# A change to a kernel

A Trainium2 kernel in raw Bass. Each change is traced through the code before it is run; then its result is given, and at the end why.

## The inputs

From the reference program:

~~~python
D_MODEL = 1024
BATCH = 1
SEQ = 1024
DEPTH = 2
DEC_BATCH = 8
DEC_SEQ = 4
PAST_LEN = 4096
PAGE_SIZE = 128
N_MIXERS = 2
N_ATTN_LAYERS = (DEPTH + 1) // 2
N_SSM_LAYERS = DEPTH // 2
N_HEADS = 8
Q_LORA = 384
KV_LORA = 256
QK_NOPE = 64
QK_ROPE = 32
QK_HEAD = QK_NOPE + QK_ROPE
V_HEAD = 64
ROPE_THETA = 10000.0
Q_BLOCK = 128
D_SSM = D_MODEL
SSM_GROUP = 16
N_GROUPS = D_SSM // SSM_GROUP
SSM_STATE = 64
DT_MIN = 0.001
DT_MAX = 0.1
D_FF = 2816
CONV_W = 3
NORM_EPS = 1e-6
kernel_name = 'mla_s5_convffn_hybrid_step'
~~~

The reference program's inputs, by name, type and shape:

~~~text
x_prompt: float32 [1, 1024, 1024]
x_sample: float32 [8, 4, 1024]
cache_ckv: float32 [1, 320, 128, 256]
cache_kpe: float32 [1, 320, 128, 32]
state_ssm_re: float32 [1, 8, 64, 64]
state_ssm_im: float32 [1, 8, 64, 64]
state_conv: float32 [2, 8, 2, 5632]
page_table: int32 [8, 32]
attn_norm: float32 [1, 1024]
attn_w_in: float32 [1, 1024, 672]
attn_q_lat_norm: float32 [1, 384]
attn_w_q_up: float32 [1, 384, 768]
attn_kv_lat_norm: float32 [1, 256]
attn_w_kv_up: float32 [1, 256, 1024]
attn_q_norm: float32 [1, 96]
attn_k_norm: float32 [1, 96]
attn_w_out: float32 [1, 512, 1024]
ssm_norm: float32 [1, 1024]
ssm_w_in: float32 [1, 1024, 1024]
ssm_log_dt: float32 [1, 64, 64]
ssm_a_re: float32 [1, 64, 64]
ssm_a_im: float32 [1, 64, 64]
ssm_b_re: float32 [1, 64, 64, 16]
ssm_b_im: float32 [1, 64, 64, 16]
ssm_c_re: float32 [1, 64, 16, 64]
ssm_c_im: float32 [1, 64, 16, 64]
ssm_d: float32 [1, 1024]
ssm_w_out: float32 [1, 1024, 2048]
ffn_norm: float32 [2, 1024]
ffn_w_up: float32 [2, 1024, 5632]
ffn_conv_w: float32 [2, 3, 5632]
ffn_conv_b: float32 [2, 5632]
ffn_w_down: float32 [2, 2816, 1024]
~~~

## The kernel

This version passes the check below. Parts that the changes do not touch are left out, as marked.

~~~python
import itertools
import math
from contextlib import ExitStack
import numpy as np
import concourse.bass as bass
from concourse import mybir
F32 = mybir.dt.float32
F32R = mybir.dt.float32r
I32 = mybir.dt.int32
ACT = mybir.ActivationFunctionType
ALU = mybir.AluOpType
AXX = mybir.AxisListType.X
P = 128
DM, KT = 1024, 8
TP, NSEQ, NDEC = 1024, 8, 4
TS = NSEQ * NDEC
T = TP + TS
# ... lines 18 to 20 left out
H, QL, KVL, NOPE, ROPE, VH = 8, 384, 256, 64, 32, 64
QKH = NOPE + ROPE
PROJ = QL + KVL + ROPE
SCALE = float(QKH) ** -0.5
PAST, PAGE = 4096, 128
NPAGE = PAST // PAGE
NEG = -1.0e30
NB = TP // P + 1
# ... lines 29 to 42 left out
def project(nc, io, resid, consts, keep):
    ident = consts["ident"]
    qT, kT, v_all, qT_s, kT_s, c_new = (keep[n] for n in ("qT", "kT", "v_all", "qT_s", "kT_s", "c_new"))
    with ExitStack() as ctx:
        def sb(name, shape, dt=F32):
            return ctx.enter_context(nc.sbuf_tensor("pj_" + name, shape, dt))
        def ps(name, shape):
            return ctx.enter_context(nc.psum_tensor("pj_" + name, shape, F32))
        def sem(name):
# ... lines 52 to 58 stand in the diff
        g_qk = sb("g_qk", [QKH, 3])
        rope = sb("rope", [P, NB, 2, ROPE])
        xb = sb("xb", [P, DM])
        junk = sb("junk", [P, 2 * H * QKH])
        junk_x = keep["o_all"][:, 0:2, :].rearrange("p a n -> p (a n)")
# ... lines 64 to 74 left out
        pj = ps("pj", [P, 2, 512])
        pq = ps("pq", [P, 2, 512])
# ... lines 77 to 92 left out
        x_stored = sem("x_stored")
        pj_done = sem("pj_done")
        pj_kept = sem("pj_kept")
# ... lines 96 to 104 left out
        qk_kept = sem("qk_kept")
# ... lines 106 to 108 left out
        h_ms = sem("h_ms")
        h_sd = sem("h_sd")
        h_done = sem("h_done")
# ... lines 112 to 117 stand in the diff
        block = ctx.enter_context(nc.Block())
        @block.sync
        def _(sp):
# ... lines 121 to 130 left out
            for part in range(4):
                k = slice(2 * part, 2 * part + 2)
                sp.dma_start(w_in[:, k, :], w_src[:, k, :]).then_inc(w_in_in[part], 16)
# ... lines 134 to 137 left out
            sp.dma_start(g_kv[:, :], io["attn_kv_lat_norm"].to_broadcast([P, KVL])).then_inc(wts_in, 16)
# ... lines 139 to 141 left out
            sp.dma_start(w_kv[:, :, :], io["attn_w_kv_up"][0].rearrange("(k p) n -> p k n", p=P)).then_inc(wkv_in, 16)
# ... lines 143 to 154 left out
            with nc.allow_non_contiguous_dma(reason="small gain vectors"):
                for n, src in enumerate((io["ffn_norm"][0:1], io["ffn_norm"][1:2], io["ssm_norm"])):
                    sp.dma_start(keep["gains"][:, n, :], src.rearrange("a (k p) -> p (a k)", p=P)).then_inc(s5_in, 16)
# ... lines 158 to 162 left out
        def _(pool):
            def step(b):
                n = rows_of(b)
                pool.wait_ge(x_kept, b + 1)
                nc.gpsimd.tensor_copy(resid[:, :, cols(b)], xT[:, :, 0:n]).then_inc(x_stored, 1)
# ... lines 168 to 177 left out
        def _(pe):
# ... lines 179 to 186 left out
            def latents(b):
                n = rows_of(b)
                pe.wait_ge(x_kept, b + 1)
                wait_at_least(pe, pj_kept, b)
# ... lines 191 to 206 left out
            def queries(b):
# ... lines 208 to 211 left out
                wait_at_least(pe, qk_kept, b)
# ... lines 213 to 217 left out
            def keys_values(b):
# ... lines 219 to 222 left out
                for h in range(2):
                    for k in range(2):
                        mm = nc.tensor.matmul(pkv[0:n, h, :], latT[:, 3 + k, 0:n], w_kv[:, k, h * 512:(h + 1) * 512],
                                              start=(k == 0), stop=(k == 1))
                mm.then_inc(kv_done, 1)
            def turn_heads(b, first, done):
                n = rows_of(b)
# ... lines 230 to 235 stand in the diff
                if in_range(i, 0, NB):
                    latents(i)
                ends = isinstance(i, int) and i == NB
                if ends:
# ... lines 240 to 246 left out
                if in_range(i, 1, NB) and not ends:
                    queries(i - 1)
                if in_range(i, 2, NB):
                    pe.wait_ge(q_kept, i - 1)
# ... lines 251 to 256 stand in the diff
            staged(pe, step, 3, NB - 2, NB + 2)
        @block.scalar
        def _(act):
# ... lines 260 to 264 left out
            def keep_xT(b):
# ... lines 266 to 268 left out
                wait_at_least(act, x_stored, b)
# ... lines 270 to 279 left out
            def keep_proj(b):
# ... lines 281 to 284 left out
                nc.scalar.activation(proj[0:n, :].rearrange("p (a n) -> p a n", a=2), pj[0:n, :, 0:PROJ // 2],
                                     ACT.Copy, scale=stat[0:n, 3:4]).then_inc(pj_kept, 1)
            def latent_squares(b):
                n = rows_of(b)
                act.wait_ge(pj_kept, b + 1)
# ... lines 290 to 296 left out
            def keep_qT(b):
                n = rows_of(b)
                act.wait_ge(q_turned, b + 1)
                dst = qT_s[:, :, :] if n == TS else qT[:, :, bass.ds(b * P, P)]
                nc.scalar.activation(dst, turn[0:QKH, :, 0:n], ACT.Copy, scale=g_qk[:, 2:3]).then_inc(q_kept, 1)
            def keep_qk(b):
# ... lines 303 to 305 left out
                nc.scalar.activation(qk[0:n, 0:H, :].rearrange("p (a h) d -> p a (h d)", a=2), pq[0:n, :, 0:QL], ACT.Copy)
                act.wait_ge(kv_done, b + 1)
                kv = pkv[0:n, :, :].rearrange("p a (h d) -> p (a h) d", h=4)
                nc.scalar.activation(qk[0:n, H:2 * H, 0:NOPE], kv[:, :, 0:NOPE], ACT.Copy).then_inc(qk_kept, 1)
            def head_squares(b):
                n = rows_of(b)
                act.wait_ge(qk_full, b + 1)
# ... lines 313 to 318 stand in the diff
                nc.scalar.activation(stat_qk[0:n, 1, :], stat_qk[0:n, 0, :], ACT.Sqrt).then_inc(h_sd, 1)
            def step(i):
# ... lines 321 to 329 left out
                    keep_qk(i - 1)
                if in_range(i, -1, NB):
# ... lines 332 to 337 stand in the diff
                    head_roots(i - 1)
                if in_range(i, -1, NB):
# ... lines 340 to 345 left out
        def _(dve):
            dve.wait_ge(g_x_in, 16)
            def scale_rows():
                for k in range(KT):
                    if k % 2 == 0:
                        dve.wait_ge(w_in_in[k // 2], 16)
                    nc.vector.tensor_scalar(w_in[:, k, :], w_in[:, k, :], g_x[:, k:k + 1], None, ALU.mult).then_inc(w_scaled, 1)
            def block_scale(b):
# ... lines 354 to 356 left out
                nc.vector.tensor_scalar(stat[0:n, 1:2], stat[0:n, 0:1], 1.0 / DM, EPS, ALU.mult, ALU.add).then_inc(x_ms, 1)
            def block_inverse(b):
                n = rows_of(b)
                dve.wait_ge(x_sd, b + 1)
                wait_at_least(dve, pj_kept, b)
                nc.vector.reciprocal(stat[0:n, 3:4], stat[0:n, 2:3]).then_inc(x_rs, 1)
            def norm_latents(b):
                n = rows_of(b)
                dve.wait_ge(l_sq, b + 1)
                nc.vector.tensor_scalar(stat[0:n, 6:8], stat[0:n, 4:6], EPS, None, ALU.add).then_inc(l_ms, 1)
                dve.wait_ge(l_sd, b + 1)
                nc.vector.reciprocal(stat[0:n, 10:12], stat[0:n, 8:10])
                dve.drain()
# ... lines 370 to 374 left out
                raw = proj[0:n, QL + KVL:]
# ... lines 376 to 380 left out
                dve.drain()
                nc.vector.tensor_tensor(kpe[0:n, 0, :], kpe[0:n, 1, :], kpe[0:n, 2, :], ALU.add).then_inc(l_done, 1)
                dve.drain()
                if n == TS:
                    nc.vector.tensor_copy(c_new[:, 0:KVL], lat[0:n, QL:])
            def keep_kT(b):
                n = rows_of(b)
                dve.wait_ge(k_turned, b + 1)
                dst = kT_s[:, :, :] if n == TS else kT[:, :, bass.ds(b * P, P)]
# ... lines 390 to 441 left out
def make_constants(nc, ctx):
    ident = ctx.enter_context(nc.sbuf_tensor("ident", [P, P], F32))
    ones = ctx.enter_context(nc.sbuf_tensor("ones", [P, P], F32))
# ... lines 445 to 500 left out
class Preparation:
    def __init__(self, nc, sb, sem, consts, early, bank):
        self.nc, self.consts, self.early, self.bank = nc, consts, early, bank
# ... lines 504 to 527 left out
    def on_tensor(self, pe):
        nc, ident = self.nc, self.consts["ident"]
# ... lines 530 to 541 left out
    def keep(self, act):
# ... lines 543 to 630 left out
    def phases(self, pool):
# ... lines 632 to 666 left out
        pool.drain()
        for n, count in ((1, 1), (2, 2), (4, 3)):
            grow(turn_a, 1, n, count)
    def aged_states(self, pool):
# ... lines 671 to 675 left out
        pool.sem_inc(self.prep_done, 1)
def attend_prompt(nc, io, consts, keep, o_all, prep_dram):
    ident, qT, kT, v_all = consts["ident"], keep["qT"], keep["kT"], keep["v_all"]
    NQ = TP // P
    with ExitStack() as ctx:
        def sb(name, shape, dt=F32):
            return ctx.enter_context(nc.sbuf_tensor("pa_" + name, shape, dt))
        def sem(name):
            return ctx.enter_context(nc.semaphore("pa_" + name))
# ... lines 685 to 687 left out
        mask = sb("mask", [P, P])
        top = sb("top", [P, 4])
        mass = sb("mass", [P, 4])
        inv = sb("inv", [P, 4])
        scores = ctx.enter_context(nc.psum_tensor("pa_scores", [P, 2, TP], F32))
        turn = ctx.enter_context(nc.psum_tensor("pa_turn", [P, 2, 4, P], F32))
        out = ctx.enter_context(nc.psum_tensor("pa_out", [P, 2, 512], F32))
        mask_clear = sem("mask_clear")
        mask_made = sem("mask_made")
# ... lines 697 to 699 left out
        p_done = sem("p_done")
        p_turned = sem("p_turned")
        pt_kept = sem("pt_kept")
# ... lines 703 to 708 stand in the diff
        prep = Preparation(nc, sb, sem, consts, EarlyInputs(o_all), scores)
# ... lines 710 to 716 stand in the diff
        def _(pool):
            nc.gpsimd.memset(mask[:, :], 0.0).then_inc(mask_clear, 1)
            pool.wait_ge(mask_clear, 1)
            nc.gpsimd.affine_select(out=mask[:, :], in_=mask[:, :], compare_op=ALU.is_ge, fill=NEG,
                                    base=0, pattern=[[-1, P]], channel_multiplier=1).then_inc(mask_made, 1)
# ... lines 722 to 736 left out
        def _(pe):
# ... lines 738 to 748 left out
            def turns(h, i):
                n = h * NQ + i
                pe.wait_ge(p_done, n + 1)
                for x, (j, m) in enumerate(groups[i]):
# ... lines 753 to 755 left out
                    for y in range(m):
                        mm = nc.tensor.transpose(turn[:, (before[i] + x) % 2, y, :], probs[:, i % 2, (j + y) * P:(j + y + 1) * P],
                                                 ident[:, :])
                    mm.then_inc(p_turned, 1)
            def values(h, i):
                n = h * NQ + i
                if not isinstance(n, int) or n >= 2:
                    pe.wait_ge(o_kept, n - 1)
                for x, (j, m) in enumerate(groups[i]):
                    pe.wait_ge(pt_kept, h * GT + before[i] + x + 1)
                    for y in range(m):
                        mm = nc.tensor.matmul(out[:, i % 2, 0:VH], probsT[:, i % 2, j + y, :],
# ... lines 768 to 776 stand in the diff
                        turns(*back(h, i, 1))
            prep.on_tensor(pe)
# ... lines 779 to 787 left out
        def _(dve):
            dve.wait_ge(mask_made, 1)
            def row_top(h, i):
# ... lines 791 to 794 left out
                dve.drain()
                nc.vector.tensor_reduce(top[:, 2 + i % 2:3 + i % 2], scores[:, i % 2, 0:(i + 1) * P], AXX, ALU.max)
                dve.drain()
# ... lines 798 to 808 left out
            def keep_out(h, i):
                n = h * NQ + i
                dve.wait_ge(p_done, n + 1)
                nc.vector.reciprocal(inv[:, i % 4:i % 4 + 1], mass[:, i % 4:i % 4 + 1]).then_inc(mass_done, 1)
                dve.drain()
                dve.wait_ge(o_done, n + 1)
                nc.vector.tensor_scalar(o_all[:, i, bass.ds(h * VH, VH)], out[:, i % 2, 0:VH],
                                        inv[:, i % 4:i % 4 + 1], None, ALU.mult).then_inc(o_kept, 1)
            def head(h, first):
                for i in range(NQ):
                    row_top(h, i)
                    if i > 0:
                        keep_probsT(h, i - 1)
                        if i > 1:
                            keep_out(h, i - 2)
                        elif not first:
                            keep_out(h - 1, NQ - 1)
                    elif not first:
# ... lines 827 to 832 stand in the diff
                head(hp * 2, False)
                head(hp * 2 + 1, False)
# ... lines 835 to 873 left out
def attend_cache(nc, io, consts, keep, o_new, w_out):
    ident, ones = consts["ident"], consts["ones"]
    qT_s, kT_s, c_new = keep["qT_s"], keep["kT_s"], keep["c_new"]
    QC = H * NDEC
    KK = KVL // P
    GP = 4
# ... lines 880 to 882 left out
    NS = P // QC
    HALF = H * NOPE // 2
    with ExitStack() as ctx:
        def sb(name, shape, dt=F32):
            return ctx.enter_context(nc.sbuf_tensor("ca_" + name, shape, dt))
        def ps(name, shape):
# ... lines 889 to 904 stand in the diff
        q_diag = keep["raw"][:, :].rearrange("p (b y c) -> p b y c", b=NSEQ, y=GP)
        mask = sb("mask", [TS, NSEQ, NDEC])
        s_new = sb("s_new", [TS, NSEQ, H, NDEC])
        cache = sb("cache", [P, 2, NPAGE, KVL + 1])
        kpe = sb("kpe", [P, RG, GP, ROPE])
        kpe_sq = sb("kpe_sq", [P, RG, GP, ROPE])
# ... lines 911 to 918 left out
        tops = sb("tops", [P, NG + 1, QC])
        scores = sb("scores", [P, 2, NPAGE + 1, QC])
        top = sb("top", [P, QC])
        top_row = sb("top_row", [QC, 1])
        top_diag = sb("top_diag", [QC, QC])
# ... lines 924 to 946 stand in the diff
        page_in = [sem(f"page_in{g}") for g in range(RG)]
        c_turned = sem("c_turned")
# ... lines 949 to 972 left out
        gather_made = sem("gather_made")
# ... lines 974 to 995 left out
        def behind(work, b, p):
            if p >= 2:
                work(b, p - 2)
            elif not isinstance(b, int) or b > 0:
                work(b - 1, NPAGE - 2 + p)
        def arrivals(b, p):
            return 32 * GP * (b * (NG // RG) + p // (GP * RG) + 1)
        def next_group(b, p):
            q = p - p % GP + GP
            return (b, q) if q < NPAGE else None if isinstance(b, int) and b == NSEQ - 1 else (b + 1, 0)
# ... lines 1006 to 1017 stand in the diff
                    sp.wait_ge(page_done, (g - RG + 1) * GP)
                    sp.wait_ge(kpe_sqd, g - RG + 1)
                    if p == 0:
                        sp.wait_ge(pages_free, (g - RG + 1) * GP)
                phys = sp.value_load(table[0:1, bass.ds(b * NPAGE + p, 1)], min_val=0, max_val=io["cache_ckv"].shape[1] - 1)
                at = p // GP % RG
                sp.dma_start(cache[:, b % 2, p, 0:KVL], io["cache_ckv"][0, phys]).then_inc(page_in[at], 16)
# ... lines 1025 to 1029 left out
        def _(pool):
# ... lines 1031 to 1036 left out
            nc.gpsimd.memset(c_new[:, KVL:], 1.0).then_inc(ones_set, 1)
            pool.wait_ge(ones_set, 1)
            nc.gpsimd.affine_select(out=mask[:, :, :], in_=mask[:, :, :], compare_op=ALU.is_ge, fill=NEG,
                                    base=0, pattern=[[-NDEC, NSEQ], [0, NDEC]], channel_multiplier=1).then_inc(mask_made, 1)
            pool.wait_ge(mask_made, 1)
            nc.gpsimd.affine_select(out=mask[:, :, :], in_=mask[:, :, :], compare_op=ALU.is_ge, fill=NEG,
                                    base=0, pattern=[[NDEC, NSEQ], [1, NDEC]], channel_multiplier=-1).then_inc(mask_made, 1)
# ... lines 1044 to 1048 left out
                    if not isinstance(g, int) or g >= RG:
                        pool.wait_ge(kpe_ss, g - RG + 1)
                    nc.gpsimd.tensor_tensor(kpe_sq[:, at, :, :], kpe[:, at, :, :], kpe[:, at, :, :], ALU.mult).then_inc(kpe_sqd, 1)
# ... lines 1052 to 1073 stand in the diff
                    pe.wait_ge(page_in[p // GP % RG], arrivals(b, p))
                if not isinstance(n, int) or n >= 2:
                    pe.wait_ge(cl_done, n - 1)
                for k in range(KK):
                    mm = nc.tensor.transpose(tc[:, p % 2, k * P:(k + 1) * P],
                                             cache[:, b % 2, p, k * P:(k + 1) * P], ident[:, :])
                mm.then_inc(c_turned, 1)
            def turn_kpe(b, p):
# ... lines 1082 to 1086 left out
                nc.tensor.transpose(tk, kpe[:, at, :, :].rearrange("p y d -> p (y d)"), ident[:, :]).then_inc(kpe_turned, 1)
# ... lines 1088 to 1092 left out
            def page(b, p):
                n = b * NPAGE + p
                ahead = (b, p + 1) if p + 1 < NPAGE else None if isinstance(b, int) and b == NSEQ - 1 else (b + 1, 0)
                if ahead:
                    turn_page(*ahead)
                pe.wait_ge(cl_done, n + 1)
                if not isinstance(n, int) or n >= 2:
# ... lines 1100 to 1105 stand in the diff
                for x, (c, wa, wb) in enumerate(split):
                    for k in range(KK):
                        nc.tensor.matmul(kn[:, p % 2, 0, 0:HALF], c[:, p % 2, k * P:(k + 1) * P], wa[:, k, :],
                                         start=(x == 0 and k == 0), stop=(x == 2 and k == KK - 1))
                        mm = nc.tensor.matmul(kn[:, p % 2, 1, 0:HALF + QC], c[:, p % 2, k * P:(k + 1) * P], wb[:, s, k, :],
                                              start=(x == 0 and k == 0), stop=(x == 2 and k == KK - 1))
# ... lines 1112 to 1117 left out
            def turn_top(b):
                if in_range(b, 1, NSEQ):
# ... lines 1120 to 1122 left out
                    nc.tensor.transpose(misc[0:QC, 0:P], top[:, :], ident[:, :]).then_inc(top_turned, 1)
            def spread_top(b):
                if in_range(b, 1, NSEQ):
                    pe.wait_ge(diag_done, b)
                    nc.tensor.matmul(misc[:, 0:QC], ones[0:QC, :], top_diag[:, :], start=True, stop=True).then_inc(top_spread, 1)
            def values(b):
                if in_range(b, 1, NSEQ):
# ... lines 1130 to 1134 left out
                    mm.then_inc(pages_free, NPAGE)
                    mm = nc.tensor.matmul(misc[0:QC, 0:KVL + 1], probs[0:TS, NPAGE, :], c_new[:, :], start=False, stop=True)
                    mm.then_inc(pv_done, 1)
            def sum_mass(b):
                if in_range(b, 2, NSEQ):
                    pe.wait_ge(gather_made, 1)
# ... lines 1141 to 1143 left out
            def turn_mean(b):
                if in_range(b, 2, NSEQ):
                    pe.wait_ge(mean_done, b - 1)
                    for k in range(KK):
                        mm = nc.tensor.matmul(misc[:, k * QC:(k + 1) * QC], part[:, k * P:(k + 1) * P], gather[:, 0, :], start=True, stop=True)
# ... lines 1149 to 1155 stand in the diff
            sequences(pe, step)
            pe.wait_ge(mean_kept, NSEQ)
            for h in range(H):
                for k in range(KK):
                    mm = nc.tensor.matmul(kn[0:TS, 0, 0, h * VH:(h + 1) * VH], mean_cT[:, k, h, :, :].rearrange("p b t -> p (b t)"),
                                          w_kv[:, k, h, NOPE:], start=(k == 0), stop=(k == KK - 1))
# ... lines 1162 to 1179 stand in the diff
                if not isinstance(n, int) or n >= 2:
                    act.wait_ge(page_done, n - 1)
                nc.scalar.activation(cT_hi[:, p % 2, :], tc[:, p % 2, 0:KVL], ACT.Copy).then_inc(ch_done, 1)
            def squares(b, p):
                n = b * NPAGE + p
# ... lines 1185 to 1187 left out
                nc.scalar.activation(sq[:, p % 2, :].rearrange("p (a c) -> p a c", a=2), kn[:, p % 2, :, 0:HALF], ACT.Square).then_inc(sq_done, 1)
# ... lines 1189 to 1206 left out
            act.wait_ge(ones_set, 1)
            keep_kpeT(0, 0)
            def root(b, g):
                act.wait_ge(ms_done, b * NG + g + 1)
                nc.scalar.activation(rms[:, 1, g % 2, :, :], rms[:, 0, g % 2, :, :], ACT.Sqrt, scale=1.0 / QKH, bias=eps[:, 0:1]).then_inc(sd_done, 1)
# ... lines 1212 to 1234 left out
        @block.vector
        def _(dve):
# ... lines 1237 to 1242 stand in the diff
            for s in range(2):
                for k in range(KK):
# ... lines 1245 to 1274 stand in the diff
                nc.vector.tensor_copy(wb_hi[:, b % 2, :, HALF:], qc[:, :, b, :]).then_inc(q_put, 1)
                nc.vector.tensor_tensor(wb_lo[:, b % 2, :, HALF:], qc[:, :, b, :], qc_hi[:, :, b, :], ALU.subtract).then_inc(q_put, 1)
            def lo(b, p):
                n = b * NPAGE + p
# ... lines 1279 to 1281 left out
                nc.vector.tensor_tensor(cT_lo[:, p % 2, :], tc[:, p % 2, 0:KVL], cT_hi[:, p % 2, :], ALU.subtract).then_inc(cl_done, 1)
            def sums(b, p):
# ... lines 1284 to 1288 left out
                nc.vector.tensor_tensor(cur, cur, kn[:, p % 2, 1, HALF:HALF + QC], ALU.add).then_inc(s_kept, 1)
                nc.vector.tensor_reduce(ssum[:, b % 2, p, :], sq[:, p % 2, :].rearrange("p (h d) -> p h d", h=H),
                                        AXX, ALU.add).then_inc(ss_done, 1)
                if p % GP == 0:
                    dve.wait_ge(kpe_sqd, g + 1)
                    nc.vector.tensor_reduce(ssum_pe[:, b % 2, p:p + GP], kpe_sq[:, p // GP % RG, :, :], AXX, ALU.add).then_inc(kpe_ss, 1)
# ... lines 1295 to 1303 left out
            def group_square(b, g):
                own = slice(g * GP, (g + 1) * GP)
                dve.drain()
                nc.vector.tensor_tensor(rms[:, 0, g % 2, :, :], ssum[:, b % 2, own, :],
                                        ssum_pe[:, b % 2, own].unsqueeze(2).to_broadcast([P, GP, H]), ALU.add).then_inc(ms_done, 1)
            def scale_group(b, g):
                dve.wait_ge(sd_done, b * NG + g + 1)
                nc.vector.reciprocal(rms[:, 2, g % 2, :, :], rms[:, 1, g % 2, :, :])
                dve.drain()
# ... lines 1313 to 1315 left out
                dve.drain()
# ... lines 1317 to 1376 left out
        mm = nc.tensor.matmul(out[0:n, b:b + 1], squares[:, b * P:b * P + n], ones[:, 0:1], start=True, stop=True)
# ... lines 1378 to 1382 left out
        mm = nc.tensor.matmul(out[c], ones[0:n, :], diagonals[0:n, TOKENS[c]], start=True, stop=True)
    return mm
BLOCKS = ((slice(0, P), slice(0, NB - 1)), (slice(0, TS), slice(NB - 1, NB)))
def add_attention(nc, io, consts, resid, o_all, o_new, inv, raw, w):
    ident = consts["ident"]
    KO = H * VH // P
    with ExitStack() as ctx:
        def sb(name, shape, dt=F32):
            return ctx.enter_context(nc.sbuf_tensor("ao_" + name, shape, dt))
        def sem(name):
            return ctx.enter_context(nc.semaphore("ao_" + name))
# ... lines 1394 to 1475 left out
NPAIR = NT // GJ
NDP = KT * NCH
def ffn(nc, io, consts, resid, shared, layer, sum_after):
    ident = consts["ident"]
    inv, h_hi, h_lo, wd = shared["inv"], shared["h_hi"], shared["h_lo"], shared["raw"]
# ... lines 1481 to 1483 left out
    with ExitStack() as ctx:
        def sb(name, shape, dt=F32):
            return ctx.enter_context(nc.sbuf_tensor(pre + name, shape, dt))
        def sem(name):
            return ctx.enter_context(nc.semaphore(pre + name))
# ... lines 1489 to 1567 left out
        def _(sp):
# ... lines 1569 to 1602 left out
            for n in range(NSEQ + 1):
                sp.wait_ge(last_kept, n // 4 + 1)
                dst = io["new_conv_prompt"][layer] if n == 0 else io["new_conv_sample"][layer, n - 1]
# ... lines 1606 to 1787 left out
        def _(dve):
            def low_up(j, half):
                n = j * 2 + half
                dve.wait_ge(wu_hi_done, n + 1)
                raw = first_raw if isinstance(n, int) and n == 0 else wu[:, half, :, :]
# ... lines 1793 to 1811 left out
                    nc.vector.tensor_tensor(diagonals[:, 0:TP].rearrange("p (b q) -> p b q", q=P), consts["ident"][:, :].unsqueeze(1).to_broadcast(shape),
                                            column[:, 1, 0:NB - 1].unsqueeze(2).to_broadcast(shape), ALU.mult).then_inc(diag_set, 1)
                    nc.vector.tensor_scalar(diagonals[0:TS, TP:], consts["ident"][0:TS, 0:TS], column[0:TS, 1, NB - 1:], None, ALU.mult).then_inc(diag_set, 1)
# ... lines 1815 to 1878 left out
            def add(g, x):
# ... lines 1880 to 1903 left out
            def step(g):
# ... lines 1905 to 1907 left out
                ends = isinstance(g, int) and g == NPAIR - 1
# ... lines 1909 to 1939 left out
def write_out(nc, io, consts, resid):
    ident = consts["ident"]
    with ExitStack() as ctx:
        def sem(name):
            return ctx.enter_context(nc.semaphore("wo_" + name))
# ... lines 1945 to 1961 left out
        def keep(eng, copy, b):
# ... lines 1963 to 1976 left out
        def _(sp):
            for b in range(NB):
                n = n_of(b)
                sp.wait_ge(kept[b % 2], b // 2 + 1)
                dst = io["y_sample"] if n == TS else io["y_prompt"][b * P:(b + 1) * P, :]
# ... lines 1982 to 1986 left out
GPB = 3
def s5_layer(nc, io, consts, resid, shared, prep_dram):
    ident = consts["ident"]
# ... lines 1990 to 1992 left out
    inv, h_hi, h_lo, gain = shared["inv"], shared["h_hi"], shared["h_lo"], shared["gains"][:, 2, :]
    raw = shared["raw"]
    w = raw[:, :].rearrange("p (k q) -> p k q", k=KT)
    with ExitStack() as ctx:
        def sb(name, shape, dt=F32):
            return ctx.enter_context(nc.sbuf_tensor("sm_" + name, shape, dt))
        def ps(name, shape):
            return ctx.enter_context(nc.psum_tensor("sm_" + name, shape, F32))
        def sem(name):
            return ctx.enter_context(nc.semaphore("sm_" + name))
# ... lines 2003 to 2029 left out
        def carve(shape):
            n = int(np.prod(shape))
            first = next(at)
# ... lines 2033 to 2037 left out
        both = carve([2, PK, L, GC])
# ... lines 2039 to 2056 left out
        w_in = sem("w_in")
# ... lines 2058 to 2124 left out
        def place(x, a):
            bank, col = (wide[:, a, :], x) if x < GPB else (corner, a)
# ... lines 2127 to 2132 left out
        def _(sp):
# ... lines 2134 to 2160 left out
            def load_u(m):
# ... lines 2162 to 2167 left out
                dst = u[m % 2]
# ... lines 2169 to 2221 left out
            for n in range(2):
                dst = io[("new_ssm_re_sample", "new_ssm_im_sample")[n]][0].rearrange(pairs_of, a=2)
                for half in range(2):
                    sp.dma_start(dst[half * P:(half + 1) * P, :], s_nat[:, n, half, :]).then_inc(stored, 16)
                dst = io[("new_ssm_re_prompt", "new_ssm_im_prompt")[n]][0, 0].rearrange("(x a) p -> x (a p)", a=2)
# ... lines 2227 to 2438 left out
        def _(act):
# ... lines 2440 to 2486 left out
            def gelu(m):
                if m >= 2:
                    act.wait_ge(y_out[m % 2], 16 * Y_SENDS * (m // 2))
                for b in range(Y_PARTS):
                    own = slice(b, 2 * GPB, 2) if b < 2 else slice(2 * GPB, GK)
                    n = GPB if b < 2 else 2
                    bank = (wide[:, 0, :], wide[:, 1, :], corner)[b]
# ... lines 2494 to 2573 left out
        def _(dve):
# ... lines 2575 to 2696 left out
            for m in range(KT):
                if m + 1 < KT:
                    low(KT + 2 * m + 2)
                if m >= 2:
# ... lines 2701 to 2703 left out
                    nc.vector.tensor_tensor(inv[:, :], u_sq[0] if m == 2 else inv[:, :], u_sq[(m - 1) % 2], ALU.add).then_inc(summed, 1)
# ... lines 2705 to 2716 left out
                nc.vector.tensor_tensor(cur, cur, prod[:, TP:].rearrange("p (t b) -> p t b", b=NSEQ), ALU.add).then_inc(added, 1)
                if m + 1 < KT:
                    low(KT + 2 * m + 3)
def build(nc, io):
# ... lines 2721 to 2726 left out
    with ExitStack() as ctx:
        def sb(name, shape, stack=ctx, dt=F32):
            return stack.enter_context(nc.sbuf_tensor(name, shape, dt))
        consts = make_constants(nc, ctx)
        resid = sb("resid", [P, KT, T])
        inv = sb("inv", [P, T])
        gains = sb("gains", [P, 3, KT])
        raw = sb("raw", [P, DM])
        prep_dram = nc.dram_tensor("s5_prep", [P, PREP], F32, kind="Internal").ap()
        with ExitStack() as mixer:
            keep = {"gains": gains, "inv": inv, "raw": raw, "qT_s": sb("qT_s", [QKH, H, TS], mixer), "kT_s": sb("kT_s", [QKH, H, TS], mixer),
# ... lines 2738 to 2743 stand in the diff
                keep["v_all"] = sb("v_all", [P, TP // P, H * VH], prompt)
                project(nc, io, resid, consts, keep)
                attend_prompt(nc, io, consts, keep, o_all, prep_dram)
            w_out = sb("w_out", [P, H * VH // P, DM], mixer)
            attend_cache(nc, io, consts, keep, o_new, w_out)
            add_attention(nc, io, consts, resid, o_all, o_new, inv, raw, w_out)
        clear_semaphores()
        shared = {"inv": inv, "gains": gains, "h_hi": sb("h_hi", [P, KT, T], dt=F32R), "h_lo": sb("h_lo", [P, KT, T], dt=F32R),
# ... lines 2752 to 2757 left out
def rope_table():
# ... lines 2759 to 2762 left out
    inv = (np.float32(10000.0) ** (-np.arange(half, dtype=np.float32) * np.float32(2.0 / ROPE))).astype(np.float32)
    ang = (pos[..., None] * inv).astype(np.float32)
    cos, sin = np.cos(ang), np.sin(ang)
    table = np.stack([np.concatenate([cos, cos], -1), np.concatenate([-sin, sin], -1)], 2)
# ... lines 2767 to 2782 left out
    io = {}
    for name, value in arrays.items():
        io[name] = nc.dram_tensor(name, value.shape, mybir.dt.from_np(value.dtype), kind="ExternalInput").ap()
    for name, shape in outputs.items():
        io[name] = nc.dram_tensor(name, shape, F32, kind="ExternalOutput").ap()
# ... lines 2788 to 2793 left out
        io[name] = io[name].rearrange(view)
# ... lines 2795 to 2799 left out
~~~

## The check

Each version is built for the chip and then run in the instruction-level simulator with its race detector on. The run must end, and the outputs must be finite and agree with the reference within bounds. A version can fail by a data race, a semaphore race, a deadlock, NaN or inf, wrong values, a read of memory that it has not written, or a refusal by the build. The simulator fills memory that was never written with NaN and refuses most reads of bytes that still belong to an earlier tile. The race detector takes semaphore waits and drains, with what follows from them, as order. Queue order serves between TensorE's matmuls and transposes, except in the row-tile case below; on another engine it does not order a compute instruction's write after an earlier compute instruction's read, whatever the distance. It also counts as data races, when nothing orders them, two engines on one PSUM bank and 32-partition quadrant, reads included; two matmuls from different row tiles of one tiling mode into one bank and quadrant; and two Pool instructions in which different Q7 cores both read or both write the same 16 partitions, the cores being counted from each operand's start partition. A wait on an engine's compute instruction covers its earlier compute instructions. Most reads of SBUF or PSUM bytes last written under another tensor's name are refused, padding included.

## Change 1, to the kernel above

~~~diff
--- before.py
+++ after.py
@@ -52,7 +52,7 @@
             return ctx.enter_context(nc.semaphore("pj_" + name))
         w_in = sb("w_in", [P, KT, PROJ])
         w_q = sb("w_q", [P, QL // P, H * QKH])
-        w_kv = sb("w_kv", [P, KVL // P, H * (NOPE + VH)])
+        w_kv = keep["w_kv"]
         g_x = sb("g_x", [P, KT])
         g_q = sb("g_q", [P, QL // P])
         g_kv = sb("g_kv", [P, KVL])
@@ -112,6 +112,8 @@
         q_turned = sem("q_turned")
         q_kept = sem("q_kept")
         k_turned = sem("k_turned")
+        wk_turned = sem("wk_turned")
+        wk_kept = sem("wk_kept")
         k_kept = sem("k_kept")
         def cols(b):
             return slice(TP, T) if isinstance(b, int) and b == NB - 1 else bass.ds(b * P, P)
@@ -230,6 +232,15 @@
                 for h in range(H):
                     mm = nc.tensor.transpose(turn[0:QKH, h, 0:n], qk[0:n, first + h, :], ident[0:n, 0:n])
                 mm.then_inc(done, 1)
+            def turn_key_weights():
+                heads = w_kv[:, :, :].rearrange("p k (h d) -> p k h d", h=H)
+                pe.wait_ge(pj_kept, NB)
+                for k, bank in enumerate((pj, pq)):
+                    if k == 1:
+                        pe.wait_ge(qk_kept, NB)
+                    for h in range(H):
+                        mm = nc.tensor.transpose(bank[0:NOPE, h // 4, (h % 4) * P:(h % 4 + 1) * P], heads[:, k, h, 0:NOPE], ident[:, :])
+                    mm.then_inc(wk_turned, 1)
             def step(i):
                 if in_range(i, 1, NB):
                     turn_latents(i - 1, 1 if in_range(i, 0, NB) else 0)
@@ -251,6 +262,8 @@
                     turn_heads(i - 2, H, k_turned)
                 if in_range(i, 1, NB) and not ends:
                     keys_values(i - 1)
+                if ends:
+                    turn_key_weights()
                 if in_range(i, -1, NB):
                     turn_x(i + 1)
             turn_x(0)
@@ -313,6 +326,11 @@
                 wait_at_least(act, h_ms, b)
                 nc.scalar.activation(junk[0:n, :], qk[0:n, :, :].rearrange("p h d -> p (h d)"), ACT.Square,
                                      scale=float(QKH) ** -0.5).then_inc(h_sq, 1)
+            def keep_key_weights():
+                act.wait_ge(x_stored, NB)
+                for k, (dst, bank) in enumerate(zip(keep["wkT"], (pj, pq))):
+                    act.wait_ge(wk_turned, k + 1)
+                    nc.scalar.activation(dst[0:NOPE, 0:H * P].rearrange("p (a n) -> p a n", a=2), bank[0:NOPE, :, :], ACT.Copy).then_inc(wk_kept, 1)
             def head_roots(b):
                 n = rows_of(b)
                 act.wait_ge(h_ms, b + 1)
@@ -332,6 +350,8 @@
                     keep_xT(i + 1)
                 if in_range(i, 1, NB):
                     head_squares(i - 1)
+                if isinstance(i, int) and i == NB:
+                    keep_key_weights()
                 if in_range(i, -1, NB):
                     squares(i + 1)
                 if in_range(i, 1, NB):
@@ -703,6 +723,11 @@
         mass_done = sem("mass_done")
         o_done = sem("o_done")
         o_kept = sem("o_kept")
+        tab_in = sem("tab_in")
+        qc_done = sem("qc_done")
+        qc_kept = sem("qc_kept")
+        qT_s, qc = keep["qT_s"], keep["qc"]
+        KK = KVL // P
         groups = [[(j, min(4, i + 1 - j)) for j in range(0, i + 1, 4)] for i in range(NQ)]
         before = [sum(len(g) for g in groups[:i]) for i in range(NQ)]
         GT = sum(len(g) for g in groups)
@@ -710,7 +735,9 @@
         block = ctx.enter_context(nc.Block())
         @block.sync
         def _(sp):
+            sp.dma_start(keep["table"][:, :], io["page_table"]).then_inc(tab_in, 16)
             prep.on_sync(sp, io, prep_dram)
+            sp.wait_ge(tab_in, 16)
         def back(h, i, d):
             return (h, i - d) if i >= d else (h - 1, i - d + NQ)
         @block.gpsimd
@@ -768,9 +795,16 @@
                                               v_all[:, j + y, bass.ds(h * VH, VH)],
                                               start=(j + y == 0), stop=(j + y == i))
                 mm.then_inc(o_done, 1)
+            def cached_queries(k):
+                for h in range(H):
+                    mm = nc.tensor.matmul(out[:, k, VH + h * TS:VH + (h + 1) * TS], keep["wkT"][k][0:NOPE, h * P:(h + 1) * P],
+                                          qT_s[0:NOPE, h, :], start=True, stop=True)
+                mm.then_inc(qc_done, 1)
             def head(h, half, first):
                 for i in range(NQ):
                     score(h, half, i)
+                    if first and i < KK:
+                        cached_queries(i)
                     if i > 1 or not first:
                         values(*back(h, i, 2))
                     if i > 0 or not first:
@@ -827,6 +861,10 @@
                         keep_probsT(h - 1, NQ - 1)
                         keep_out(h - 1, NQ - 2)
             head(0, True)
+            dve.wait_ge(qc_done, KK)
+            for k in range(KK):
+                nc.vector.tensor_copy(qc[:, k, :, :].rearrange("p b (h t) -> p b h t", h=H),
+                                      out[:, k, VH:VH + H * TS].rearrange("p (h b t) -> p b h t", h=H, b=NSEQ)).then_inc(qc_kept, 1)
             head(1, False)
             prep.inverse(dve)
             with dve.Fori(1, H // 2) as hp:
@@ -889,16 +927,15 @@
             return ctx.enter_context(nc.psum_tensor("ca_" + name, shape, F32))
         def sem(name):
             return ctx.enter_context(nc.semaphore("ca_" + name))
-        table = sb("table", [1, NSEQ * NPAGE], I32)
-        w_kv = sb("w_kv", [P, KK, H, NOPE + VH])
+        table = keep["table"]
+        w_kv = keep["w_kv"][:, :, :].rearrange("p k (h d) -> p k h d", h=H)
         wa_hi = sb("wa_hi", [P, KK, HALF], F32R)
         wa_lo = sb("wa_lo", [P, KK, HALF], F32R)
         wb_hi = sb("wb_hi", [P, 2, KK, HALF + QC], F32R)
         wb_lo = sb("wb_lo", [P, 2, KK, HALF + QC], F32R)
         shared = sb("shared", [P, H * KVL])
-        wkT = shared[0:NOPE, :].rearrange("p (h c) -> p h c", h=H)
         probs = shared[:, 0:(NPAGE + 1) * QC].rearrange("p (n c) -> p n c", c=QC)
-        qc = sb("qc", [P, KK, NSEQ, QC])
+        qc = keep["qc"]
         qc_hi = sb("qc_hi", [P, KK, NSEQ, QC], F32R)
         q_rope = sb("q_rope", [P, NSEQ, QC])
         q_rep = sb("q_rep", [P, NSEQ, QC])
@@ -924,23 +961,18 @@
         inv_mass = sb("inv_mass", [P, 1])
         part = sb("part", [P, KVL + 1])
         mean_cT = keep["inv"][:, 0:KK * H * TS].rearrange("p (k h b t) -> p k h b t", k=KK, h=H, b=NSEQ)
-        gather = keep["inv"][:, KK * H * TS:KK * H * TS + P].rearrange("p (s c) -> p s c", c=QC)
+        gather = sb("gather", [P, NS, QC])
         tc = ps("tc", [P, 2, 512])
         kn = ps("kn", [P, 2, 2, 512])
         rope_bank = ps("rope_bank", [P, 512])
         tk, sr = rope_bank[:, 0:P], rope_bank[:, P:2 * P]
         misc = ps("misc", [P, 512])
-        tab_in = sem("tab_in")
         w_out_in = sem("w_out_in")
-        w_in = sem("w_in")
         ones_set = sem("ones_set")
         mask_made = sem("mask_made")
         rope_put = sem("rope_put")
         rope_rep = sem("rope_rep")
         wk_split = sem("wk_split")
-        wk_turned = sem("wk_turned")
-        wkT_kept = sem("wkT_kept")
-        qc_done = sem("qc_done")
         qc_kept = sem("qc_kept")
         ready = sem("ready")
         new_done = sem("new_done")
@@ -1006,12 +1038,6 @@
         block = ctx.enter_context(nc.Block())
         @block.sync
         def _(sp):
-            sp.dma_start(table[:, :], io["page_table"]).then_inc(tab_in, 16)
-            sp.dma_start(w_kv[:, :, :, :], io["attn_w_kv_up"][0].rearrange("(k p) (h d) -> p k h d", p=P, h=H)).then_inc(w_in, 16)
-            sp.wait_ge(rope_put, 1)
-            for y in range(GP):
-                sp.dma_start(q_rep[y * ROPE:(y + 1) * ROPE, :, :], q_rope[NOPE:QKH, :, :]).then_inc(rope_rep, 16)
-            sp.wait_ge(tab_in, 16)
             def page(b, p):
                 g = b * NG + p // GP
                 if p % GP == 0 and (not isinstance(g, int) or g >= RG):
@@ -1052,22 +1078,9 @@
             sequences(pool, lambda b: stream(b, page, {}))
         @block.tensor
         def _(pe):
-            pe.wait_ge(w_in, 16)
-            for h in range(H):
-                for k in range(KK):
-                    mm = nc.tensor.transpose(kn[0:NOPE, k, h // 4, (h % 4) * P:(h % 4 + 1) * P], w_kv[:, k, h, 0:NOPE], ident[:, :])
-            mm.then_inc(wk_turned, 1)
-            pe.wait_ge(wkT_kept, 2)
-            for h in range(H):
-                for k in range(KK):
-                    mm = nc.tensor.matmul(misc[:, (k * H + h) * TS:(k * H + h + 1) * TS], wkT[:, h, k * P:(k + 1) * P],
-                                          qT_s[0:NOPE, h, :], start=True, stop=True)
-            mm.then_inc(qc_done, 1)
             for h in range(H):
                 mm = nc.tensor.matmul(rope_bank[0:TS, h * TS:(h + 1) * TS], kT_s[:, h, :], qT_s[:, h, :], start=True, stop=True)
             mm.then_inc(new_done, 1)
-            pe.wait_ge(ready, GP + 1)
-            pe.wait_ge(wk_split, 4)
             def turn_page(b, p):
                 n = b * NPAGE + p
                 if p % GP == 0:
@@ -1100,6 +1113,8 @@
                     pe.wait_ge(sq_done, n - 1)
                     pe.wait_ge(s_kept, n - 1)
                 if p == 0:
+                    if isinstance(b, int) and b == 0:
+                        pe.wait_ge(wk_split, 4)
                     pe.wait_ge(q_put, 2 * (b + 1))
                 s = b % 2
                 split = ((cT_hi, wa_hi, wb_hi), (cT_hi, wa_lo, wb_lo), (cT_lo, wa_hi, wb_hi))
@@ -1149,7 +1164,9 @@
                     mm.then_inc(mean_turned, 1)
             pe.sem_inc(pages_free, NPAGE - (RG - 1) * GP)
             turn_page(0, 0)
+            pe.wait_ge(ready, 1)
             turn_kpe(0, 0)
+            pe.wait_ge(ready, 1 + GP)
             rope_scores(0, 0)
             def step(b):
                 stream(b, page, {3: sum_mass, 5: turn_mean, 8: turn_top, 11: spread_top, 20: values})
@@ -1162,18 +1179,15 @@
             mm.then_inc(o_done, 1)
         @block.scalar
         def _(act):
-            act.wait_ge(w_in, 16)
+            act.wait_ge(rope_put, 1)
+            for y in range(GP):
+                act.dma_start(q_rep[y * ROPE:(y + 1) * ROPE, :, :], q_rope[NOPE:QKH, :, :]).then_inc(rope_rep, 16)
+            nc.scalar.activation(qc_hi[:, :, :, :], qc, ACT.Copy).then_inc(qc_kept, 1)
             nc.scalar.activation(wa_hi[:, :, :].rearrange("p k (h d) -> p k h d", h=H // 2), kh[:, :, 0:H // 2, :], ACT.Copy).then_inc(wk_split, 1)
             for s in range(2):
                 for k in range(KK):
                     copied = nc.scalar.activation(wb_hi[:, s, k, 0:HALF].rearrange("p (h d) -> p h d", h=H // 2), kh[:, k, H // 2:, :], ACT.Copy)
             copied.then_inc(wk_split, 1)
-            act.wait_ge(wk_turned, 1)
-            for k in range(KK):
-                nc.scalar.activation(wkT[:, :, k * P:(k + 1) * P].rearrange("p (a h) c -> p a h c", a=2),
-                                     kn[0:NOPE, k, :, :].rearrange("p a (h c) -> p a h c", h=4), ACT.Copy).then_inc(wkT_kept, 1)
-            act.wait_ge(qc_kept, 1)
-            nc.scalar.activation(qc_hi[:, :, :, :], qc[:, :, :, :], ACT.Copy).then_inc(qc_kept, 1)
             def hi(b, p):
                 n = b * NPAGE + p
                 act.wait_ge(c_turned, n + 1)
@@ -1237,6 +1251,23 @@
             half = slice(NOPE, QKH)
             nc.vector.tensor_copy(q_rope[half, :, :].rearrange("p b (h t) -> p b h t", h=H),
                                   qT_s[half, :, :].rearrange("p h (b t) -> p b h t", b=NSEQ)).then_inc(rope_put, 1)
+            nc.vector.tensor_tensor(gather[:, 0, :], ident[:, 0:QC], ident[:, QC:2 * QC], ALU.add)
+            for g in range(2, NS):
+                dve.drain()
+                nc.vector.tensor_tensor(gather[:, 0, :], gather[:, 0, :], ident[:, g * QC:(g + 1) * QC], ALU.add)
+            dve.drain()
+            for g in range(1, NS):
+                copied = nc.vector.tensor_copy(gather[:, g, :], gather[:, 0, :])
+            copied.then_inc(gather_made, 1)
+            dve.wait_ge(new_done, 1)
+            dve.wait_ge(mask_made, 2)
+            nc.vector.tensor_tensor(s_new[:, :, :, :].rearrange("p b h t -> p h b t"),
+                                    rope_bank[0:TS, 0:H * TS].rearrange("p (h b t) -> p h b t", h=H, b=NSEQ),
+                                    mask[:, :, :].unsqueeze(1).to_broadcast([TS, H, NSEQ, NDEC]), ALU.add).then_inc(ready, 1)
+            dve.wait_ge(ones_set, 1)
+            dve.wait_ge(rope_rep, 16 * GP)
+            for y in range(GP):
+                nc.vector.tensor_copy(q_diag[y * ROPE:(y + 1) * ROPE, :, y, :], q_rep[y * ROPE:(y + 1) * ROPE, :, :]).then_inc(ready, 1)
             dve.wait_ge(wk_split, 2)
             nc.vector.tensor_tensor(wa_lo[:, :, :].rearrange("p k (h d) -> p k h d", h=H // 2), kh[:, :, 0:H // 2, :],
                                     wa_hi[:, :, :].rearrange("p k (h d) -> p k h d", h=H // 2), ALU.subtract).then_inc(wk_split, 1)
@@ -1245,30 +1276,7 @@
                     split = nc.vector.tensor_tensor(wb_lo[:, s, k, 0:HALF].rearrange("p (h d) -> p h d", h=H // 2), kh[:, k, H // 2:, :],
                                                     wb_hi[:, s, k, 0:HALF].rearrange("p (h d) -> p h d", h=H // 2), ALU.subtract)
             split.then_inc(wk_split, 1)
-            dve.wait_ge(qc_done, 1)
-            for k in range(KK):
-                nc.vector.tensor_copy(qc[:, k, :, :].rearrange("p b (h t) -> p b h t", h=H),
-                                      misc[:, k * H * TS:(k + 1) * H * TS].rearrange("p (h b t) -> p b h t", h=H, b=NSEQ))
-            dve.drain()
-            dve.sem_inc(qc_kept, 1)
-            dve.wait_ge(qc_kept, 2)
-            dve.wait_ge(new_done, 1)
-            dve.wait_ge(mask_made, 2)
-            nc.vector.tensor_tensor(s_new[:, :, :, :].rearrange("p b h t -> p h b t"),
-                                    rope_bank[0:TS, 0:H * TS].rearrange("p (h b t) -> p h b t", h=H, b=NSEQ),
-                                    mask[:, :, :].unsqueeze(1).to_broadcast([TS, H, NSEQ, NDEC]), ALU.add).then_inc(ready, 1)
-            dve.wait_ge(ones_set, 1)
-            nc.vector.tensor_tensor(gather[:, 0, :], ident[:, 0:QC], ident[:, QC:2 * QC], ALU.add)
-            for g in range(2, NS):
-                dve.drain()
-                nc.vector.tensor_tensor(gather[:, 0, :], gather[:, 0, :], ident[:, g * QC:(g + 1) * QC], ALU.add)
-            dve.drain()
-            for g in range(1, NS):
-                copied = nc.vector.tensor_copy(gather[:, g, :], gather[:, 0, :])
-            copied.then_inc(gather_made, 1)
-            dve.wait_ge(rope_rep, 16 * GP)
-            for y in range(GP):
-                nc.vector.tensor_copy(q_diag[y * ROPE:(y + 1) * ROPE, :, y, :], q_rep[y * ROPE:(y + 1) * ROPE, :, :]).then_inc(ready, 1)
+            dve.wait_ge(qc_kept, 1)
             def put_queries(b):
                 if not isinstance(b, int) or b >= 2:
                     dve.wait_ge(page_done, (b - 1) * NPAGE)
@@ -2738,6 +2746,10 @@
                     "c_new": sb("c_new", [TS, KVL + 1], mixer)}
             o_all = keep["o_all"] = sb("o_all", [P, TP // P, H * VH], mixer)
             o_new = sb("o_new", [TS, H * VH], mixer)
+            keep["w_kv"] = sb("w_kv", [P, KVL // P, H * (NOPE + VH)], mixer)
+            keep["table"] = o_new[0:1, 0:NSEQ * NPAGE].bitcast(I32)
+            keep["wkT"] = (raw, inv)
+            keep["qc"] = inv[:, KVL // P * H * TS:2 * (KVL // P) * H * TS].rearrange("p (k b c) -> p k b c", k=KVL // P, b=NSEQ)
             with ExitStack() as prompt:
                 keep["qT"] = sb("qT", [QKH, H, TP], prompt)
                 keep["kT"] = sb("kT", [QKH, H, TP], prompt)
~~~

### Trace

1. Hunks in order.
- `project`: `w_kv` becomes `keep["w_kv"]`; new semaphores `wk_turned`, `wk_kept`.
- PE `turn_key_weights` writes 8 transposes into `pj`, then 8 into `pq`, at step NB.
- ACT `keep_key_weights` copies those banks to `raw[0:64, 0:1024]` and `inv[0:64, 0:1024]`.
- `attend_prompt`: semaphores `tab_in`, `qc_done`, `qc_kept`; SP loads the table into a view of `o_new`.
- PE `cached_queries(k)` writes `out[:, k, 64:320]` in head 0 at i = 0 and 1.
- DVE copies `out` banks 0 and 1 to `qc` (`inv[:, 512:1024]`) between `head(0, True)` and `head(1, False)`.
- `attend_cache`: buffers replaced, `gather` becomes its own tensor, the preamble is cut, and the `q_rep` DMAs move to ACT.
- PE waits on `wk_split` and `ready` move; the DVE preamble is reordered.
- `build`: `w_kv` is held in `mixer`, with the views for `table`, `wkT` and `qc`.

2. `turn_key_weights`: each source is `heads[:, k, h, 0:NOPE]`, [128, 64], so the result is [64, 128]. For h = 7 it lands in `bank[0:64, 1, 384:512]`, inside [P, 2, 512]. NB = 9. `pe.wait_ge(pj_kept, NB)` puts it after ACT's last `keep_proj`, and `pe.wait_ge(qk_kept, NB)` after ACT's last read of `pq`. Both banks are free by those waits.

3. Can ACT and PE block each other at i = 9? PE reaches the transposes after `pe.wait_ge(q_kept, i - 1)`, value 8, which needs `keep_qT(7)`. ACT runs `keep_qk(8)`, `head_squares(8)`, then `keep_key_weights`. Where `keep_qT` is called is left out. Lines 321 to 329, before `keep_qk`, have room for it; the printed lines show no cycle.

4. The ACT copies: destination `dst[0:64, 0:1024]` split as 2 x 512, source `bank[0:64, :, :]`, shapes equal. `act.wait_ge(x_stored, NB)` covers the Pool's reads of `xT`, and `wk_turned` covers earlier PE reads. Whether other temporaries of `project` live in `raw` or `inv` is in left-out lines. `wk_kept` has no waiter, and the PE reads `wkT` only in the next Block.

5. Table: `o_new[0:1, 0:256].bitcast(I32)` is 256 four-byte words under one tensor name. SP's DMA is followed by `sp.wait_ge(tab_in, 16)`. The loads in `attend_cache` precede the page DMAs, on which the final result in `o_new` depends through `page_in`. No early overwrite is seen.

6. `cached_queries`: columns run to 64 + 8*32 = 320, under 512. Head 0 gives `cached_queries(0)` at i = 0 in bank 0 and `cached_queries(1)` at i = 1 in bank 1. `values(0, 0)` starts at i = 2. Every new matmul is complete in itself (`start=True, stop=True`), so a later `start` clearing the bank's bits loses no partial sum; the Trainium skill's PSUM page says the bits are cleared and the data kept. Columns 64:320 survive `values`, which writes 0:64.

7. Does `qc` overwrite `wkT[1]` too early? `qc` is `inv[:, 512:1024]` and `wkT[1]` is `inv[0:64, 0:1024]`. `dve.wait_ge(qc_done, KK)` needs 2, after the last matmul that reads `inv`. Ordered.

8. Question: while DVE copies from `out`, may the PE write the same bank? DVE's last trip of `head(0, True)`, i = 7, is `row_top(0, 7)`, `keep_probsT(0, 6)`, `keep_out(0, 5)`. Then it waits only for `qc_done` = 2, met long before, and reads `out[:, 0, 64:320]` on all 128 partitions.

9. PE side: head 0, i = 7 ends with `score(0, 7)`, `values(0, 5)`, `turns(0, 6)`. Head 1, i = 0 is a score, then `values(*back(1, 0, 2))`, which is `values(0, 6)` with n = 6. It writes `out[:, 0, 0:VH]`, bank 0.
- Its first wait is `pe.wait_ge(o_kept, n - 1)`, value 5, met by `keep_out(0, 4)` in DVE's trip i = 6.
- Its other waits are `pt_kept` for the two groups of row 6, the first met by `keep_probsT(0, 6)`, which DVE runs before `keep_out(0, 5)`, the second by ACT's `keep_probsT(0, 6)`.

Both conditions can be met before the qc copy begins, so neither places the copy before the matmul.

10. Is the opposite order given? `keep_out(0, 5)` waits `o_done` >= 6, which is `values(0, 5)`. `values(0, 6)` raises `o_done` to 7, and DVE first waits for 7 in `keep_out(0, 6)`, in head 1 after the copies. The copy therefore does not follow `values(0, 6)` either.

11. Could the left-out waits of `score(1, ., 0)` hold the PE back? They would have to depend on something DVE does after the copies start. Between `keep_out(0, 5)` and head 1 the only DVE increments are `qc_kept`, and the diff, which created that semaphore in `attend_prompt`, adds no wait on it there. A wait for DVE's head 1, `row_top(1, 0)`, cannot gate the score it reads. The PE is not held.

12. So the DVE read of bank 0 and the PE write to bank 0 are unordered in the same bank and all quadrants. Distinct columns do not help: the Trainium skill's PSUM page says two engines in one bank and 32-partition quadrant collide whatever the addresses, reads included.

13. Bank 1: the k = 1 copy against `values(0, 7)`, which waits for `pt_kept` of row 7. The first group's comes from `keep_probsT(0, 7)` in DVE's head 1, after both copies. The earlier write `values(0, 5)` is covered by `o_done` >= 6. Bank 1 is ordered; only bank 0 is exposed.

14. `attend_cache` waits. `wk_split` reaches 2 on ACT and 4 on DVE, and PE's wait for 4 now stands at b = 0, p = 0 before the first `kn` use. `ready` = 1 follows the read of `rope_bank` into `s_new`, and PE waits for it before `turn_kpe` writes `tk` there. `ready` = 5 covers the four `q_diag` copies before `rope_scores`. ACT issues the `q_rep` DMAs after `rope_put`, and DVE waits `rope_rep` = 64. `qc_kept` = 1 now comes from ACT's `qc_hi` copy, before `put_queries`. All counts can be met.

15. Space: `w_kv` adds 8 KiB per partition while `attend_prompt` runs; `attend_cache` drops its own 8 KiB `w_kv`, 2 KiB `qc` and 1 KiB table and gains 512 bytes of `gather`. The totals cannot be formed from what is printed.

16. Weighing: the riskiest unseen matters are the placement of `keep_qT` and the temporaries of `project`; neither shows a fault. Steps 8 to 12 show an unordered pair with every printed wait followed, independent of timing: DVE's k = 0 copy from `out` bank 0 against the PE's `values(0, 6)`. The forecast is a data race by PSUM bank conflict in `attend_prompt`.

Verdict before the run: it fails with a data race (chance of passing: 6 in 100).

### Result

The version failed with a data race.

~~~text
PsumBankConflict: PSUM bank conflict (core 0): DVE READ(pa_out) and the earlier PE WRITE(pa_out) both use PSUM bank 6, partitions 0-31, and nothing orders them: the earlier instruction is PE instruction #608 and engine DVE is only synchronized with PE instructions through #600.
Prior Instruction I-1632 :  PE Matmult out=[dt.float32@pa_out_set:[[1024, 128], [1, 64]]] in=[dt.float32@v_all_set+1536:[[4096, 128], [1, 64]], dt.float32@pa_probsT_set+384:[[2048, 128], [1, 128]]] start_tensor_calc=False stop_tensor_calc=False tile_size=(128, 128) tile_position=(0, 0) 
Current Instruction I-2430 : DVE TensorCopy wait:S[pa_qc_done]>=2 out=[dt.float32@inv_set+512:[[1056, 128], [1, 256]]] in=[dt.float32@pa_out_set+64:[[1024, 128], [4, 8], [32, 8], [1, 4]]]  update:S[pa_qc_kept]++1
~~~

## Trying a fix

Steps 8 to 12 found it. PE #608 is the fourth matmul of `values(0, 6)`: `v_all` offset 1536 = 3 * 512, `probsT` offset 384 = 3 * 128. DVE's k = 0 copy I-2430 knows PE only through #600. `values` needs a wait on `qc_kept`.

~~~diff
--- before.py
+++ after.py
@@ -787,4 +787,6 @@
             def values(h, i):
                 n = h * NQ + i
+                if isinstance(n, int) and n == NQ - 2:
+                    pe.wait_ge(qc_kept, KK)
                 if not isinstance(n, int) or n >= 2:
                     pe.wait_ge(o_kept, n - 1)
~~~

The wait puts `values(0, 6)` and all later writes to `out` behind both copies. No cycle appears: DVE reaches the copies after `row_top(0, 7)`, `keep_probsT(0, 6)` and `keep_out(0, 5)`, whose PE work precedes the wait, and `qc_kept` reaches 2 = `KK`. The first head is static, so the test for 6 is met once. The remaining risk is a fault in the rearranged `attend_cache` that the stop concealed; its printed counts agree. Chance of passing: 83 in 100.

The patched version passed the check.

The pass bears out steps 8 to 12 and runs `attend_cache` to its end; the patched version was not run on a chip. The patch cures the fault: `values(0, 6)` now waits for both copies. Count 1 would serve bank 0, since step 13 has bank 1 ordered already. With count 2 the overlap of `values(0, 6)` with the `k = 1` copy, which reads bank 1, is given up as well. By step 9 PE calls `values(0, 6)` in head 1, so the test needs that head to be static too, and not only the first. Those calls are left out; the pass bears it out, since without the emitted wait the program would be the one that failed.

## Why change 1 failed

The deciding rule, from the check and the Trainium skill's PSUM page, goes by bank and quadrant; disjoint columns do not help. That page reports a hardware error and wrong reads, so a chip is harmed when the accesses overlap.

Before the change, `keep_out` was the printed reader of `out`, held by `o_done`, and `values` waited for `o_kept` before reusing a bank. The queries had `misc` in `attend_cache`.

The trace in hindsight. The forecast was right. Steps 8 to 10 decided it, naming the `k = 0` copy and `values(0, 6)`; the message's offsets agree with that pair. Step 11 reasoned about the left-out waits of `score`, and the message settles that nothing there orders the pair. Steps 3, 4 and 15 rested partly on left-out lines: `keep_qT` placement, temporaries in `raw` or `inv`, and space. The patched version's pass, with those parts unchanged, shows no fault there under this check. No second fault was named.

To carry over. When a new result is parked in unused columns of a PSUM bank that another engine's pipeline keeps writing, check that every write to that bank in the quadrants of the copy out is ordered before or after that copy, since disjoint columns do not separate the engines. Software pipelining into the next head can issue such writes before the copy.
